# A change to a kernel

A Trainium2 kernel in Tile. Each change is traced through the code before it is run; then its result is given, and at the end why.

## The inputs

From the reference program:

~~~python
D_MODEL = 1024
BATCH = 1
SEQ = 256
DEPTH = 2
GRID_W = 64
CTX_LEN = 256
F32 = jnp.float32
HY_W = 384
HY_ORDER = 2
HY_SHORT = 3
HY_EMB = 33
HY_HID = 64
RET_HEADS = 6
RET_DH = 64
RET_W = RET_HEADS * RET_DH
RET_CHUNK = 64
ROPE_BASE = 10000.0
ML_HEADS = 4
ML_DH = 64
ML_W = ML_HEADS * ML_DH
ML_SHORT = 3
ML_CHUNK = 64
MIX_W = HY_W + RET_W + ML_W
N_BRANCH = 3
HY_OFF = 0
RET_OFF = HY_OFF + 3 * HY_W
ML_OFF = RET_OFF + 4 * RET_W
MLG_OFF = ML_OFF + 4 * ML_W
GATE_OFF = MLG_OFF + 4 * ML_HEADS
N_IN = GATE_OFF + N_BRANCH * D_MODEL
D_FF = ((8 * D_MODEL // 3 + 127) // 128) * 128
N_EXPERTS = 8
TOP_K = 2
N_DENSE = (DEPTH + 1) // 2
N_MOE = DEPTH // 2
EPS = 1e-6
kernel_name = 'hybrid_hyena_retnet_mlstm_moe_dit'
~~~

The reference program's inputs, by name, type and shape:

~~~text
x: float32 [1, 256, 1024]
c: float32 [1, 1024]
ctx: float32 [1, 256, 1024]
c_ctx: float32 [1024]
w_mod: float32 [2, 1024, 6144]
b_mod: float32 [2, 6144]
g_mix: float32 [2, 1024]
g_ffn: float32 [2, 1024]
w_in: float32 [2, 1024, 6800]
b_in: float32 [2, 6800]
hy_conv: float32 [2, 3, 1152]
hy_f1: float32 [2, 33, 64]
hy_fb1: float32 [2, 64]
hy_f2: float32 [2, 64, 64]
hy_fb2: float32 [2, 64]
hy_f3: float32 [2, 64, 1536]
hy_decay: float32 [2, 1536]
hy_skip: float32 [2, 2, 384]
ret_decay: float32 [2, 2, 6]
ml_conv: float32 [2, 3, 512]
ml_gate_bias: float32 [2, 2, 2, 4]
w_up: float32 [2, 1024, 1024]
w_out: float32 [2, 1024, 1024]
ffn_w1: float32 [1, 1024, 2816]
ffn_w3: float32 [1, 1024, 2816]
ffn_w2: float32 [1, 2816, 1024]
moe_router: float32 [1, 1024, 8]
moe_router_b: float32 [1, 8]
moe_w1: float32 [1, 8, 1024, 2816]
moe_w3: float32 [1, 8, 1024, 2816]
moe_w2: float32 [1, 8, 2816, 1024]
g_final: float32 [1024]
~~~

## The kernel

This version passes the check below. Parts that the changes do not touch are left out, as marked.

~~~python
import math
from collections import deque
from contextlib import ExitStack, contextmanager
import numpy as np
import concourse.bass as bass
import concourse.tile as tile
from concourse import mybir
from concourse._compat import with_exitstack
F32 = mybir.dt.float32
F32R = mybir.dt.float32r
BF16 = mybir.dt.bfloat16
I32 = mybir.dt.int32
# ... lines 13 to 19 left out
T = 256
# ... lines 21 to 34 left out
def m_rows():
    tiles = [g * Q + o + c0 + np.arange(P) for o in (0, 256) for c0 in (0, P) for g in range(4)]
    tiles += [g * Q + 512 + 64 * (g % 2) + np.arange(P) for g in range(4)]
    tiles += [np.concatenate([(g + 1) * Q + 512 + np.arange(64), g * Q + 640 + np.arange(64)]) for g in (0, 2)]
    return np.concatenate(tiles)
# ... lines 40 to 46 left out
    _off += KD * _w
IN_ELEMS = _off
IN_AT = {n: (w, o) for n, _, w, o in IN_CHUNKS}
BRANCHES = ((2, 768, 2), (0, 0, 3), (1, 384, 3))
MOD_PARTS = [(l, s) for l in range(2) for s in range(6) if l or s >= 2]
FF_CHUNKS = [(i * 384, 384) for i in range(7)] + [(2688, 128)]
COLS = {}
_off = 0
for _n, _w in (
    ("hv", 3), ("hx1", 3), ("hx2", 3), ("rq", 3), ("rk", 3), ("rg", 3), ("mq", 2), ("mk", 2), ("mo", 2),
    ("gate", 24), ("bmod", 48), ("gmix", 8), ("gffn", 8), ("hconv", 27), ("mconv", 12), ("skip", 6),
    ("fb1", 1), ("fb2", 1),
):
    COLS[_n] = (_off, _w)
    _off += _w
NCOL = _off
ROWS = {}
_off = 0
for _n, _w in (("rv", 384), ("mv", 256), ("mgb", 16), ("mgb2", 16), ("rdec", 12), ("hdec", 1536)):
    ROWS[_n] = (_off, _w)
    _off += _w
NROW = _off
def host_layout(inp):
    a = {k: np.asarray(v) for k, v in inp.items()}
    f = np.float32
    out = {}
    xt = np.concatenate([a["x"][0], a["ctx"][0]], 0).T
    out["xt"] = xt.reshape(KD, P, 2 * T).transpose(1, 0, 2)
    cc = np.stack([a["c"][0], a["c_ctx"]], 0)
    out["cc"] = cc.reshape(2, KD, P).transpose(2, 1, 0)
    def kblock(w, c0, n):
        k = w.shape[0] // P
        return w[:, c0:c0 + n].reshape(k, P, n).transpose(1, 0, 2).reshape(P, k * n)
    wm = a["w_mod"].reshape(2, KD, P, 6144).transpose(0, 2, 1, 3)
    out["wm0"] = np.stack([wm[0][:, :, s * 512:s * 512 + 512] for s in range(4)])
    out["wmod"] = np.stack([wm[l][:, :, s * 1024:s * 1024 + 1024] for l, s in MOD_PARTS])
    perm = [d * 8 + t * 4 + h for t in range(2) for d in range(2) for h in range(4)]
    win, wg, wout = [], [], []
    for l in range(2):
        parts = []
        for n, c0, w, _ in IN_CHUNKS:
            if n == "mv":
                w_mv = np.concatenate([a["w_in"][l][:, c0:c0 + 256], a["w_in"][l][:, 3712:3728][:, perm]], 1)
                blk = kblock(w_mv, 0, w)
            else:
                blk = kblock(a["w_in"][l], c0, w)
            parts.append(blk)
        win.append(np.concatenate(parts, 1))
        wg.append(np.concatenate([
            b for i, r0, kn in BRANCHES for j in range(4)
            for b in (kblock(a["w_in"][l], 3728 + i * 1024 + j * 256, 256),
                      kblock(a["w_up"][l][r0:r0 + kn * P], j * 256, 256))], 1))
        wout.append(np.concatenate([kblock(a["w_out"][l], j * 256, 256) for j in range(4)], 1))
    out["win"], out["wg"], out["wout"] = np.stack(win), np.stack(wg), np.stack(wout)
    def ff13(w1, w3, chunks):
        parts = []
        for c0, n in chunks:
            parts += [kblock(w1, c0, n), kblock(w3, c0, n)]
        return np.concatenate(parts, 1)
    out["ff13"] = ff13(a["ffn_w1"][0], a["ffn_w3"][0], FF_CHUNKS)
    w2 = a["ffn_w2"][0]
    out["ff2"] = np.concatenate(
        [kblock(w2[f0 * P:(f0 + fn) * P], j * 256, 256) for f0, fn in F_PARTS for j in range(4)], 1)
    steps = [np.concatenate([g * Q + o + np.arange(w) for g in range(4)]) for o, w in M_COLS]
    out["mo13"] = np.stack([np.concatenate([kblock(a[n][0, e][:, at], 0, len(at)) for at in steps for n in ("moe_w1", "moe_w3")], 1)
                            for e in range(NE)])
    rows = m_rows()
    out["mo2"] = np.stack([kblock(a["moe_w2"][0, e][rows], 0, D) for e in range(NE)])
    out["wr"] = kblock(a["moe_router"][0], 0, NE)
    cols, rows = [], []
    for l in range(2):
        b = a["b_in"][l]
        def col(v):
            return v.reshape(-1, P).T
        seg = {
            "hv": col(b[0:384]), "hx1": col(b[384:768]), "hx2": col(b[768:1152]),
            "rq": col(b[1152:1536]), "rk": col(b[1536:1920]), "rg": col(b[2304:2688]),
            "mq": col(b[2688:2944]), "mk": col(b[2944:3200]), "mo": col(b[3456:3712]),
            "gate": col(b[3728:]), "bmod": col(a["b_mod"][l]),
            "gmix": col(a["g_mix"][l]), "gffn": col(a["g_ffn"][l]),
# ... lines 127 to 133 stand in the diff
            b[1920:2304], b[3200:3456], b[3712:3728][perm],
            a["ml_gate_bias"][l].transpose(1, 0, 2).reshape(-1), a["ret_decay"][l].reshape(-1), a["hy_decay"][l]]))
    out["cols"], out["rows"] = np.stack(cols), np.stack(rows)
    out["f1"], out["f2"], out["f3"] = a["hy_f1"], a["hy_f2"], a["hy_f3"]
    out["tail"] = np.concatenate([a["g_final"], a["moe_router_b"][0]])
    b5 = np.zeros((P, 256), f)
    b5[0::32] = a["b_mod"][1][5120:].reshape(4, 256)
    out["b5"] = b5
    t = np.arange(T)
    k = np.arange(P)
    dft = []
    for odd in range(2):
        ang = np.pi * (((2 * k[None, :] + 1) * (2 * k[:, None] + odd)) % 1024) / 512.0
        dft += [np.cos(ang) / T, np.sin(ang) / T]
    ang = np.pi * (((2 * k[None, :] + 1) * (2 * k[:, None] + 1)) % 2048) / 1024.0
    cm, sm_, sg = np.cos(ang), np.sin(ang), np.where(k % 2, -1.0, 1.0)
    dft += [cm, sg[:, None] * sm_, sm_, sg[:, None] * cm]
    dft += [sm_ * sg[None, :], cm * sg[None, :]]
    out["dft"] = np.concatenate(dft, 1)
    pos = t.astype(f)
    bands = np.linspace(1e-4, 15, 16, dtype=f)
    z = (f(2.0 * np.pi) * pos / f(T))[:, None] * bands[None, :]
    tn = pos / f(T - 1)
    out["feats"] = np.concatenate([tn[:, None], np.cos(z), -np.sin(z)], -1).T
    inv = 1.0 / (10000.0 ** (np.arange(16) / 16.0))
    row, colid = t // 64, t % 64
    cos = np.zeros((64, T))
    sin = np.zeros((64, T))
    for half, ids in ((0, row), (1, colid)):
        g = ids[None, :] * inv[:, None]
        b0 = half * 32
        cos[b0:b0 + 16] = cos[b0 + 16:b0 + 32] = np.cos(g)
        sin[b0:b0 + 16] = -np.sin(g)
        sin[b0 + 16:b0 + 32] = np.sin(g)
    rope = np.concatenate([np.tile(cos, (2, 1)), np.tile(sin, (2, 1))], 1)
    p = np.arange(P)
    dl = np.arange(384)[None, :] - 128 - p[:, None]
    out["rtab"] = np.concatenate([rope, dl, np.maximum(dl, 0), np.broadcast_to(t + 1, (P, T))], 1)
    c = np.zeros((P, 8))
    for tt in range(2):
        c[:, tt] = 255 - (tt * P + p)
        c[:, 2 + tt] = tt * P + p
        c[:, 4 + tt] = -tn[tt::2]
    out["pcol"] = c
    eye = np.eye(P)
    rp = np.zeros((P, P))
    for m in range(P):
        q = m % 32
        rp[m - q + (q + 16) % 32, m] = 1.0
    le = (p[:, None] <= p[None, :]).astype(f)
    ge = (p[:, None] >= p[None, :]).astype(f)
    out["sq"] = np.stack([eye, rp, le, ge, NEG * (1 - le), NEG * (1 - ge), le - eye,
                          np.broadcast_to(p[None, :], (P, P))], 1)
    s8 = np.zeros((64, 8))
    for r in range(8):
        s8[32 * (r // 4) + r % 4, r] = 1.0
    out["sel"] = s8
    ms = np.zeros((P, 4))
    for g in range(4):
        ms[32 * g, g] = 1.0
    out["msel"] = ms
    return {k: np.ascontiguousarray(v, dtype=f) for k, v in out.items()}
N_MI = 10
FIRST = {'acp': 9, 'yp': 6, 'gtp': 4}
N_WMP = 2
SECOND = {'acp': 6, 'yp': 6, 'gtp': 2}
N_S5 = 5
N_K5 = 2
N_RO = 2
N_RA = 2
N_RM = 2
N_S3 = 6
N_R3 = 2
N_S2 = 3
N_WF2 = 3
N_WF = 5
N_WFY = 1
BANKS = {'mm': 3, 'pa': 2, 'pb': 2, 'pm': 1}
MERGE_BANKS = (('mm',), ('mm', 'pb'), ('mm', 'pa', 'pb'))
LATER = (1000, 1500, 1000, 2600, 2400, 2000, 2600, 2000, 200, 3200, 600)
FILTER_AT = 1
FFN_BANKS = ('mm', 'pb')
# ... lines 216 to 230 left out
def kernel_body(ctx: ExitStack, tc: tile.TileContext, A, out):
    nc = tc.nc
    V, S, G, PE = nc.vector, nc.scalar, nc.gpsimd, nc.tensor
    def dbg(name, ap):
        if DBG is not None and name in DBG:
            nc.sync.dma_start(DBG[name], ap)
    cst = ctx.enter_context(tc.tile_pool(name="cst", bufs=1))
    smp = ctx.enter_context(tc.tile_pool(name="smp", bufs=2))
# ... lines 239 to 245 left out
    def open_weights(st, wf=2, wh=2):
        PL["wf"] = st.enter_context(tc.tile_pool(name="wfp", bufs=wf))
        PL["wh"] = st.enter_context(tc.tile_pool(name="whp", bufs=wh))
        PL["ring"] = [("wf",), ("wh",)]
        return st
    def open_moe(st):
        for n in ("h0", "h1", "y"):
            PL[n] = st.enter_context(tc.tile_pool(name=f"ps_{n}", bufs=1, space=PSUM))
        PL["px"] = st.enter_context(tc.tile_pool(name="ps_px", bufs=2, space=PSUM))
# ... lines 255 to 258 left out
    def bank(tag, name):
        return PL[tag].tile([P, 512], F32, name=name, tag=tag)
    def mm_ps(name):
        mm_at[0] += 1
        return bank(PL["mms"][mm_at[0] % len(PL["mms"])], name)
    def px(name):
        return bank("px" if "px" in PL else "pa", name)
    def const(name, src, shape, eng=None):
        t = cst.tile(list(shape), F32, name=name, tag=name)
        (eng or nc.sync).dma_start(t, src)
# ... lines 269 to 277 left out
        at = tc.cur_priority
# ... lines 279 to 284 left out
    def raw_piece(src, n, name, ring=None, after=None):
        w = (ring or PL["wf"]).tile([P, PL["slot"]], F32, name=f"{name}_f", tag="wf")
        if after is not None:
            G.tensor_copy(w[0:1, 0:1], after[0:1, 0:1].bitcast(F32))
        nc.sync.dma_start(w[:, :n], src)
        return w[:, :n // 2], w[:, n // 2:n]
    def piece(src, n, name):
        fp, hp_ = (PL[r[count_of[0] % len(r)]] for r in PL["ring"])
        count_of[0] += 1
        w = fp.tile([P, PL["slot"]], F32, name=f"{name}_f", tag="wf")
        nc.sync.dma_start(w[:, :n], src)
        wh = hp_.tile([P, PL["slot"]], F32R, name=f"{name}_h", tag="wh")
        wl = hp_.tile([P, PL["slot"]], F32R, name=f"{name}_l", tag="wl")
# ... lines 298 to 307 left out
    def chunk(src, off, k, c, name, cuts=None):
# ... lines 309 to 311 left out
        for i, kn in enumerate(cuts):
            res.order += [(k, i) for k in range(len(res), len(res) + kn) for i in (0, 1)]
            res.order += [(k, 2) for k in range(len(res), len(res) + kn)]
            h, l = piece(src[:, off + len(res) * c: off + (len(res) + kn) * c], kn * c, f"{name}_{i}")
# ... lines 316 to 318 left out
    def two_parts(src, hi, lo):
        S.activation(hi, src, AF.Copy)
        V.tensor_sub(lo, src, hi.bitcast(F32))
# ... lines 322 to 324 left out
    def mm3(ps, ws, acts, js=slice(None)):
        for n, (k, i) in enumerate(ws.order):
            w, a = term(ws[k], acts[k], i)
            PE.matmul(ps, w[:, js], a, start=(n == 0), stop=(n == len(ws.order) - 1))
    def mmo(name, ws, acts, nj, nt, m=P):
# ... lines 330 to 336 left out
        for n, (k, i) in enumerate(ws.order):
# ... lines 338 to 343 left out
    cc = const("cc", A["cc"], [P, KD, 2])
    cols = [const("cols0", A["cols"][0], [P, NCOL]), None]
# ... lines 346 to 358 left out
    def C(l, n, i=0, w=1):
        return cols[l][:, COLS[n][0] + i: COLS[n][0] + i + w]
    def rsqrt(v, shape, name, post=1.0):
        y = smp.tile(shape, F32, name=f"{name}_y", tag=f"{name}_y")
        t = smp.tile(shape, F32, name=f"{name}_t", tag=f"{name}_t")
        hv = smp.tile(shape, F32, name=f"{name}_hv", tag=f"{name}_hv")
# ... lines 365 to 374 left out
    def log_sigmoid(x, shape, name):
        e = smp.tile(shape, F32, name=f"{name}_e", tag=f"{name}_e")
        s = smp.tile(shape, F32, name=f"{name}_s", tag=f"{name}_s")
        q = smp.tile(shape, F32, name=f"{name}_q", tag=f"{name}_q")
        r = smp.tile(shape, F32, name=f"{name}_r", tag=f"{name}_r")
# ... lines 380 to 394 left out
        modT.append(cst.tile([P, 48, 2], F32, name=f"modT{l}", tag=f"modT{l}"))
        a_mix.append(cst.tile([P, KD, 2], F32, name=f"amix{l}", tag=f"amix{l}"))
        a_ffn.append(cst.tile([P, KD, 2], F32, name=f"affn{l}", tag=f"affn{l}"))
    row5 = cst.tile([P, 256], F32, name="row5", tag="row5")
    def mod_gain(l, part, k0, n):
        for p_, gname, dst in ((1, "gmix", a_mix), (4, "gffn", a_ffn)):
            if p_ == part:
                V.scalar_tensor_tensor(dst[l][:, k0:k0 + n], modT[l][:, 8 * part + k0:8 * part + k0 + n], 1.0,
                                       C(l, gname, k0, n).unsqueeze(2).to_broadcast([P, n, 2]), op0=ALU.add, op1=ALU.mult)
    def mod_first(s, tiles):
        pm = bank("pm", f"mod0_{s}") if s % 2 else mm_ps(f"mod0_{s}")
        for k in range(KD):
            wt = tiles[k](f"wm0_{s}_{k}")
            nc.sync.dma_start(wt, A["wm0"][s, :, k])
            for g in range(4):
                PE.matmul(pm[32 * g:32 * g + 32, 0:P], sT[:, k], wt[:, g * P:g * P + P], start=(k == 0), stop=(k == KD - 1))
        rows = smp.tile([P, 256], F32, name=f"modrow{s}", tag="modrow")
        S.activation(rows[:, 0:P], pm[:, 0:P], AF.Copy)
        PE.transpose(pm[:, P:2 * P], rows[:, 0:P], ident)
        V.tensor_tensor(modT[0][:, 4 * s:4 * s + 4], pm[:, P:2 * P].rearrange("p (g r) -> p g r", g=4)[:, :, 0:2],
                        C(0, "bmod", 4 * s, 4).unsqueeze(2).to_broadcast([P, 4, 2]), op=ALU.add)
        mod_gain(0, s // 2, 4 * (s % 2), 4)
    def mod_part(l, part, ring=None, after=None, spare=()):
        pm, spare = None, list(spare)
        for k in range(KD):
            src, name = A["wmod"][MOD_PARTS.index((l, part)), :, k], f"wm{l}_{part}_{k}"
            if spare and spare[0] is None:
                spare.pop(0)
                w = raw_piece(src, 1024, name, ring)
            elif spare:
                w = [spare.pop(0)(f"{name}_{i}") for i in range(2)]
                for i in range(2):
                    nc.sync.dma_start(w[i], src[:, i * 512:i * 512 + 512])
            else:
                w = raw_piece(src, 1024, name, ring, after)
            pm = bank("pm", f"mod{l}_{part}") if pm is None else pm
# ... lines 431 to 433 left out
            if k < KD - 1:
                yield True
        rows = smp.tile([P, 256], F32, name=f"modrow{l}_{part}", tag="modrow")
        if (l, part) == (1, 5):
            nc.sync.dma_start(rows, A["b5"])
            V.tensor_tensor(row5, pm[:, 0:256], rows, op=ALU.add)
            return
        S.activation(rows, pm[:, 0:256], AF.Copy)
        for c in range(2):
            PE.transpose(pm[:, 256 + c * P:256 + c * P + P], rows[:, c * P:c * P + P], ident)
        V.tensor_tensor(modT[l][:, 8 * part:8 * part + 8].rearrange("p (g c) r -> p g c r", g=4),
                        pm[:, 256:512].rearrange("p (c g r) -> p g c r", c=2, g=4)[:, :, :, 0:2],
                        C(l, "bmod", 8 * part, 8).rearrange("p (g c) -> p g c", g=4)
                        .unsqueeze(3).to_broadcast([P, 4, 2, 2]), op=ALU.add)
        mod_gain(l, part, 0, 8)
        yield True
    layL, layR = ctx.enter_context(ExitStack()), ctx.enter_context(ExitStack())
    hlp = layL.enter_context(tc.tile_pool(name="hlp", bufs=16))
    mip = layL.enter_context(tc.tile_pool(name="mip", bufs=N_MI))
    layM = layL.enter_context(ExitStack())
    def open_merge(st, **n):
        for name, bufs in n.items():
            PL[name] = st.enter_context(tc.tile_pool(name=name, bufs=bufs))
    open_merge(layM, **FIRST)
    s5p = layR.enter_context(tc.tile_pool(name="s5p", bufs=N_S5, side="right"))
    tbp = layR.enter_context(tc.tile_pool(name="tbp", bufs=2, side="right"))
    lcp = layR.enter_context(tc.tile_pool(name="lcp", bufs=1, side="right"))
    def of(pool, tag, name, dt=F32):
        return pool.tile([P, 512], dt, name=name, tag=tag)
    def mi(name, dt=F32):
        return of(mip, "mi", name, dt)
    def ac(name, dt=F32):
        return of(PL["acp"], "acc", name, dt)
    def hl(name, dt=F32):
        return of(hlp, "hl", name, dt)
    def gt(name, dt=F32):
        return of(PL["gtp"], "gt", name, dt)
    def scratch(tag, w, bufs):
        def new(name, n=w, dt=F32):
            return s5p.tile([P, w], dt, name=name, tag=tag, bufs=bufs)[:, :n]
        return new
    s5 = scratch("s5", 512, N_S5)
    k5 = scratch("k5", 512, N_K5)
    ro = scratch("ro", 512, N_RO)
    ra = scratch("ra", 512, N_RA)
    rm = scratch("rm", 512, N_RM)
    s3 = scratch("s3", 384, N_S3)
    r3 = scratch("r3", 384, N_R3)
    s2 = scratch("s2", 256, N_S2)
    def several(new, name, n, W):
        res = []
        for i in range(n):
            if W == 512 or i % 2 == 0:
                t = new(f"{name}{i}")
            res.append(t[:, (i % 2) * 256:(i % 2) * 256 + 256] if W == 256 else t)
        return res
    sT = cst.tile([P, KD, 32], F32, name="sT", tag="sT")
    V.memset(sT, 0.0)
    tc_ = cst.tile([P, KD, 2], F32, name="tcc", tag="tcc")
    S.activation(tc_, cc, AF.Tanh, scale=0.5)
    V.tensor_scalar(tc_, tc_, 1.0, 0.5, op0=ALU.add, op1=ALU.mult)
    V.tensor_mul(sT[:, :, 0:2], tc_, cc)
    dft = lcp.tile([P, 10, P], F32, name="dft", tag="dft")
    F_AT, I_AT = ((4, 5), (6, 7)), ((4, 8), (6, 9))
    def back(t):
        return t[..., 127::-1]
    x0 = []
    def first_loads():
        nc.sync.dma_start(pcol, A["pcol"])
        for k in range(KD):
            x0.append(mi(f"x{k}"))
            nc.scalar.dma_start(x0[k], A["xt"][:, k])
        nc.sync.dma_start(sq, A["sq"][:, 0:4])
        V.tensor_copy(identb, ident)
    def more_constants():
        mk0 = s5("mk0")
        for t, src in ((mk0[:, 0:256], A["sq"][:, 4:6].rearrange("p a b -> p (a b)")),
                       (sel, A["sel"]), (wr, A["wr"].rearrange("p (k e) -> p k e", k=KD)), (msel, A["msel"]), (cols[1], A["cols"][1])):
            nc.sync.dma_start(t, src)
        V.tensor_copy(maskb, mk0[:, 0:256].rearrange("p (a b) -> p a b", a=2))
# ... lines 514 to 521 stand in the diff
        V.tensor_scalar(k, k, -12582912.0, None, op0=ALU.add)
        c1 = 6.28125
        c2 = TWO_PI - c1
        V.scalar_tensor_tensor(x, k, -c1, x, op0=ALU.mult, op1=ALU.add)
        V.scalar_tensor_tensor(x, k, -c2, x, op0=ALU.mult, op1=ALU.add)
        V.tensor_scalar(x, x, math.pi, -math.pi, op0=ALU.min, op1=ALU.max)
        S.activation(dst, x, AF.Sin)
# ... lines 529 to 537 stand in the diff
        PE.matmul(ph[:64, :T], f1, feats, start=True, stop=True)
# ... lines 539 to 565 stand in the diff
                if dr == 1 and tt == 0:
                    V.memset(w[0:1], 0.0)
                hh[dr, tt] = w
        for tt in range(2):
            pt = k5(f"fp{l}{o}{tt}", 384)
            G.tensor_add(pt, hh[0, tt], hh[1, tt])
            G.tensor_sub(hh[0, tt], hh[0, tt], hh[1, tt])
            pq.append((pt, hh[0, tt]))
        for kind in range(2):
            pk = []
            for odd in range(2):
                pk.append(bank("pa" if l else "pb", f"pk{l}{o}{kind}{odd}")[:, :384])
                PE.matmul(pk[odd], dft[:, 2 * odd + kind], pq[odd][kind], start=True, stop=True)
            ev_ = k5(f"kev{l}{o}{kind}", 384)
            S.activation(ev_, pk[0], AF.Copy)
            ev_, od_ = (v.rearrange("p (c f) -> p c f", c=3) for v in (ev_, pk[1]))
            V.tensor_add(kt[:, :, kind * 2], ev_, od_)
            if kind == 0:
                V.tensor_sub(kt[:, :, 1], ev_, od_)
            else:
                V.tensor_sub(kt[:, :, 3], od_, ev_)
        Ks[l, o] = kt
    def norm_scale(x, name):
        acc = s5(f"{name}acc")
        for k in range(KD):
            q = acc if k == 0 else s5(f"{name}sq{k}")
            S.activation(q, x[k], AF.Square)
            if 0 < k < KD - 1:
                V.tensor_add(acc, acc, q)
        for j, eng in enumerate((V, G)):
            sl = slice(j * T, j * T + T)
            eng.tensor_add(acc[:, sl], acc[:, sl], q[:, sl])
        pt = px(f"{name}ss")
        for tt in range(4):
            PE.matmul(pt[:, tt:tt + 1], acc[:, tt * P:(tt + 1) * P], ones[:, 0:1], start=True, stop=True)
        v = smp.tile([P, 4], F32, name=f"{name}v", tag="nv")
        V.tensor_scalar(v, pt[:, 0:4], 1.0 / D, EPS, op0=ALU.mult, op1=ALU.add)
        r = rsqrt(v, [P, 4], "n")
        pb = px(f"{name}rb")
        dg = s5(f"{name}dg")
        for tt in range(4):
            V.tensor_scalar(dg[:, tt * P:(tt + 1) * P], ident, r[:, tt:tt + 1], None, op0=ALU.mult)
            PE.matmul(pb[:, tt * P:(tt + 1) * P], ones, dg[:, tt * P:(tt + 1) * P], start=True, stop=True)
        rb = s5(f"{name}rbs")
        S.activation(rb, pb, AF.Copy)
        return rb, pb
    def norm_T(x, l, a, sh_part, name):
        rb, pb = rb0 if name == "n0" else norm_scale(x, name)
        hi, lo = [], []
        for k in range(KD):
            h = (s5 if name == "n0" else rm)(f"{name}h{k}")
            if name != "n0":
                a_, b_ = hl(f"{name}hi{k}", F32R), hl(f"{name}lo{k}", F32R)
                for j in range(2):
                    sl = slice(j * T, j * T + T)
                    bi = modT[l][:, sh_part * 8 + k, j:j + 1]
                    V.scalar_tensor_tensor(h[:, sl], x[k][:, sl], a[l][:, k, j:j + 1], (pb if k < FROM_PSUM else rb)[:, sl],
                                           op0=ALU.mult, op1=ALU.mult)
                    S.activation(a_[:, sl], h[:, sl], AF.Identity, bias=bi)
                    V.scalar_tensor_tensor(b_[:, sl], h[:, sl], bi, a_[:, sl].bitcast(F32), op0=ALU.add, op1=ALU.subtract)
                hi.append(a_)
                lo.append(b_)
                continue
            (G if k % 2 else V).tensor_mul(h, x[k], rb)
            for j in range(2):
                sl = slice(j * T, j * T + T)
                sc, bi = a[l][:, k, j:j + 1], modT[l][:, sh_part * 8 + k, j:j + 1]
                if j:
                    S.activation(h[:, sl], h[:, sl], AF.Identity, scale=sc, bias=bi)
                else:
                    V.tensor_scalar(h[:, sl], h[:, sl], sc, bi, op0=ALU.mult, op1=ALU.add)
            a_, b_ = two_parts(h, hl(f"{name}hi{k}", F32R), hl(f"{name}lo{k}", F32R))
            hi.append(a_)
            lo.append(b_)
        return hi, lo
    def on_act(dst, src):
        S.activation(dst, src, AF.Copy)
    XC = [{"S": on_act, "V": V.tensor_copy, "G": G.tensor_copy}[c] for c in XC_ON]
    layV, vp = ctx.enter_context(ExitStack()), None
    def layer(l, x, mixed=None, merged=None, done=None, behind=None):
# ... lines 646 to 662 left out
        vp = layV.enter_context(tc.tile_pool(name=f"vp{l}", bufs=1, side="right"))
        rows = vp.tile([P, ROWS["hdec"][0]], F32, name=f"rows{l}", tag="rows")
        nc.sync.dma_start(rows, A["rows"][l:l + 1, 0:ROWS["hdec"][0]].to_broadcast([P, ROWS["hdec"][0]]))
        def R(n):
            return rows[:, ROWS[n][0]: ROWS[n][0] + ROWS[n][1]]
        def pieces(n):
            w, off = IN_AT[n]
            return chunk(A["win"][l], off, KD, w, f"w{l}{n}")
        def product(name, ws, acts, nt, evac, m=P, ordered=False):
            nj = max(1, ws[0][0].shape[1] // P)
            if nt == 512 and not ordered:
                for j in range(nj):
                    ps = mm_ps(f"{name}{j}")
                    mm3(ps, ws, acts, slice(j * P, j * P + m))
                    evac(j, ps)
            else:
                for j, ps in enumerate(mmo(name, ws, acts, nj, nt, m)):
# ... lines 680 to 684 left out
        def proj_tok(n, evac):
# ... lines 686 to 688 left out
            banks = [mm_ps(f"u{l}{n}{b}") if b < 3 else bank("pa" if n == "mv" else "pb", f"u{l}{n}{b}") for b in range(4 // per)]
            outs = [banks[tt // per][:, (tt % per) * w:(tt % per) * w + w] for tt in range(4)]
            for m, (k, i) in enumerate(ws.order):
# ... lines 692 to 698 left out
        def conv(j, ps, cname, wname, widx, ntile, dst, nt, sc=None):
            ns = nt // T
            raw = s5p.tile([P, 2, 258], F32, name=f"raw{l}{cname}{j}", tag="raw", bufs=1)
            G.memset(raw[:, 0:ns, 0:258:257], 0.0)
            S.activation(raw[:, 0:ns, 1:257], ps[:, :nt].rearrange("p (s t) -> p s t", s=ns), AF.Identity,
                         bias=C(l, cname, j))
            o = dst[:, :nt].rearrange("p (s t) -> p s t", s=ns)
            def wc(i):
                return C(l, wname, i * ntile + widx) if sc is None else sc[:, i * ntile + widx:i * ntile + widx + 1]
# ... lines 708 to 712 left out
        def y_cut(k, src):
# ... lines 714 to 717 left out
            y[k] = two_parts(src[:, :W], *hi_lo)
# ... lines 719 to 739 left out
        for i in range(3):
            V.tensor_scalar(mcw[:, i * 4:i * 4 + 2], C(l, "mconv", i * 4, 2), 0.5, None, op0=ALU.mult)
            V.tensor_scalar(mcw[:, i * 4 + 2:i * 4 + 4], C(l, "mconv", i * 4 + 2, 2), 0.0625, None, op0=ALU.mult)
# ... lines 743 to 757 left out
        V.tensor_scalar(o5, C(l, "mo", 0, 2), 0.5, None, op0=ALU.mult)
# ... lines 759 to 768 left out
        pB = bank("pa", f"ml{l}B")
# ... lines 770 to 781 left out
        par = bank("pa", f"ml{l}ar")
        for tt in range(4):
# ... lines 784 to 790 left out
        pBL = bank("pa", f"ml{l}BL")
        for i, tt in enumerate((2, 3)):
# ... lines 793 to 795 left out
        for p0, c0 in ((0, 511), (32, T)):
            sl = slice(p0, p0 + 32)
# ... lines 798 to 803 left out
        pgl = bank("pa", f"ml{l}gl")
# ... lines 805 to 807 left out
        pgc = bank("pa", f"ml{l}gc")
        for tt in range(4):
# ... lines 810 to 824 left out
        for s in seqs:
            src = gr[:, s * T:s * T + T].unsqueeze(1).to_broadcast([64, 2, T])
            gx[s] = [gt(f"gx{l}{s}{i}", F32R)[:64] for i in range(2)]
            two_parts(src, *(t.rearrange("p (a t) -> p a t", a=2) for t in gx[s]))
# ... lines 829 to 837 left out
        def finish():
            stats(hsum.rearrange("p (g e) -> p g e", e=64), 8, f"ml{l}", 0.5)
            pt = bank("pa", f"ml{l}ot{items[0][0]}")
            for i, (s, j) in enumerate(items):
# ... lines 842 to 844 left out
            for i, (s, j) in enumerate(items):
                sl = slice(s * T, s * T + T)
                V.scalar_tensor_tensor(mo[j][:, sl], mo[j][:, sl], 1.0, pt[:, i * 256:i * 256 + 256], op0=ALU.add, op1=ALU.mult)
            items.clear()
        for j in range(2):
            nm = f"ml{l}{j}"
            ptk = bank("pa", f"{nm}kt")
            for tt in range(2):
                PE.transpose(ptk[:, tt * P:(tt + 1) * P], mk[j][:, T + tt * P:T + (tt + 1) * P], ident)
            kds = k5(f"{nm}kds")
# ... lines 855 to 859 left out
            pC = bank("pa", f"{nm}C")
# ... lines 861 to 864 left out
            cb = s3(f"{nm}Cb")
# ... lines 866 to 870 left out
            for s in seqs:
                ws = {}
                for h in range(2):
                    pS = bank("pa", f"{nm}s{s}{h}")
                    for b, (st_, tt) in enumerate(blocks):
# ... lines 876 to 878 left out
                    for dr in range(2):
                        hd = 2 * j + h
                        r = dr * 4 + hd
                        pW = bank("pa", f"{nm}w{s}{h}{dr}")
# ... lines 883 to 887 left out
                        w = s3(f"{nm}W{s}{h}{dr}")
# ... lines 889 to 894 left out
                for dr in range(2):
                    pn = bank("pa", f"{nm}n{s}{dr}")
                    for tt in range(2):
                        for h in range(2):
                            use = [b for b in range(3) if blocks[b + dr][1] == tt]
                            for i, b in enumerate(use):
                                PE.matmul(pn[:, (tt * 2 + h) * 65:(tt * 2 + h) * 65 + 65], ws[dr, h][:, b * P:(b + 1) * P],
                                          mv[:, 2 * s + blocks[b + dr][0], 2 * j + h], start=(i == 0), stop=(i == len(use) - 1))
                    nb_ = s3(f"{nm}nb{s}{dr}")
                    nv = nb_[:, :260].rearrange("p (t h e) -> p t h e", t=2, h=2)
                    if s == 0:
                        pi = bank("pa", f"{nm}i{dr}")
# ... lines 907 to 919 left out
                    ho = s2(f"{nm}ho{s}{dr}")
# ... lines 921 to 938 left out
        for which, n in enumerate(("hv", "hx1", "hx2")):
            proj(n, hy_evac(which))
        def hyena():
            groups = [[(0, c), (1, c)] for c in range(3)] if both else [[(0, 0), (0, 1)], [(0, 2)]]
            for g, blocks in enumerate(groups):
# ... lines 944 to 946 left out
                for o in range(2):
# ... lines 948 to 958 left out
                    pt = bank("pb", f"{nm}t")
# ... lines 960 to 967 left out
                    for kind in range(2):
                        pf = bank("pb", f"{nm}f{kind}")
# ... lines 970 to 987 left out
                    py = bank("pb", f"{nm}y")
# ... lines 989 to 994 left out
                    if both:
                        zov, sk = zo.rearrange("p (b n) -> p b n", b=2), C(l, "skip", o * 3 + c0)
# ... lines 997 to 1001 left out
                    else:
                        for b, (s, c) in enumerate(blocks):
                            zob, sk = zo[:, b * T:(b + 1) * T], C(l, "skip", o * 3 + c)
# ... lines 1005 to 1014 left out
        V.tensor_scalar(q8, C(l, "rq", 0, 3), 0.125, None, op0=ALU.mult)
        rg5 = smp.tile([P, 3], F32, name=f"rg5{l}", tag="rg5")
        V.tensor_scalar(rg5, C(l, "rg", 0, 3), 0.5, None, op0=ALU.mult)
# ... lines 1018 to 1022 left out
        def rk_evac(j, ps):
            S.activation(rk[j], ps, AF.Identity, bias=C(l, "rk", j))
        def rg_evac(j, ps):
            S.activation(rg[j][:, :W], ps[:, :W], AF.Tanh, scale=0.5, bias=rg5[:, j:j + 1])
            V.tensor_scalar(rg[j][:, :W], rg[j][:, :W], 1.0, None, op0=ALU.add)
            V.scalar_tensor_tensor(rg[j][:, :W], ps[:, :W], C(l, "rg", j), rg[j][:, :W], op0=ALU.add, op1=ALU.mult)
# ... lines 1029 to 1036 left out
        nc.sync.dma_start(rtab, A["rtab"])
# ... lines 1038 to 1040 left out
        for dr in range(2):
# ... lines 1042 to 1052 left out
        def retention():
            og, items = None, []
            def finish():
                n = len(items) * 256
                stats(og[:, :n].rearrange("p (g e) -> p g e", e=64), n // 64, f"ret{l}", 0.5)
                pt = bank("pa", f"ret{l}ot{items[0][0]}{items[0][1]}")
                for c0 in range(0, n, P):
                    PE.transpose(pt[:, c0:c0 + P], og[:, c0:c0 + P], ident)
                for i, (s, j) in enumerate(items):
                    sl = slice(s * T, s * T + T)
# ... lines 1063 to 1066 left out
            for j in range(3):
                nm = f"ret{l}{j}"
                for nme, t in (("q", rq[j]), ("k", rk[j])):
                    pr = bank("pa", f"{nm}r{nme}")
                    PE.matmul(pr[:, :T], rperm, t[:, :T], start=True, stop=True)
                    tm = s2(f"{nm}rt{nme}")
# ... lines 1073 to 1075 left out
                ptk = bank("pa", f"{nm}kt")
                for tt in range(2):
                    PE.transpose(ptk[:, tt * P:(tt + 1) * P], rk[j][:, T + tt * P:T + (tt + 1) * P], ident)
                kds = k5(f"{nm}kds")
# ... lines 1080 to 1083 left out
                pS = bank("pa", f"{nm}S")
# ... lines 1085 to 1088 left out
                sb = s2(f"{nm}Sb")
                G.memset(sb[:, :256], 0.0)
                sbv = sb[:, :256].rearrange("p (d e) -> p d e", d=2)
# ... lines 1092 to 1109 left out
                for s in seqs:
                    at = []
                    pas = [bank("pa", f"{nm}a{h}{s}") for h in range(2)]
                    for i, stile in enumerate((1, 0)):
# ... lines 1114 to 1117 left out
                    for h in range(2):
                        pa = pas[h]
                        a_ = ra(f"{nm}A{h}{s}")
                        V.tensor_tensor(a_[:, 0:T], pa[:, 0:T], Ms[h][:, 0:T], op=ALU.mult)
                        V.tensor_tensor(a_[:, T:512], pa[:, T:512], Ms[h][:, P:P + T], op=ALU.mult)
                        at.append(a_)
                    po = bank("pa", f"{nm}o{s}")
                    for tt in range(2):
                        ts = slice(tt * P, tt * P + P)
# ... lines 1127 to 1129 left out
                        for h in range(2):
                            mms += [(slice(tt * P + h * 64, tt * P + h * 64 + 64), at[h][:, i * T + tt * P:i * T + tt * P + P],
                                     rv[:, 2 * s + stile, (2 * j + h) * 64:(2 * j + h) * 64 + 64]) for i, stile in enumerate((1, 0))]
                        for i, (cs, a_, b_) in enumerate(mms):
# ... lines 1134 to 1148 left out
        V.tensor_scalar(gb5, C(l, "gate", 0, 24), 0.5, None, op0=ALU.mult)
# ... lines 1150 to 1152 left out
        for bi, (i, r0, kn) in enumerate(BRANCHES):
# ... lines 1154 to 1156 left out
            for jp in range(4):
                w = chunk(A["wg"][l], off, KD + kn, 256, f"wg{l}{i}{jp}", cuts=(4, 4, kn))
# ... lines 1159 to 1172 left out
        if both:
            x = []
            for k in range(KD):
                xk = mi(f"xr{k}")
                nc.sync.dma_start(xk, A["xt"][:, k])
                x.append(xk)
# ... lines 1179 to 1182 left out
        for jp in range(4):
            wo = chunk(A["wout"][l], jp * 2048, KD, 256, f"wout{l}{jp}", cuts=(4, 4))
            PL["last"] = wo[-1][0]
            def o_evac(j2, ps):
                j = jp * 2 + j2
                for s in range(W // T):
                    sl = slice(s * T, s * T + T)
# ... lines 1190 to 1195 left out
    def dense_ffn(x, then):
# ... lines 1197 to 1200 left out
        for pi, (f0, fn) in enumerate(F_PARTS):
            hh = []
            for ci in range(8):
# ... lines 1204 to 1212 left out
                for wi in range(2):
                    w = chunk(A["ff13"], 2 * KD * c0 + wi * KD * n, KD, n, f"fw{wi}{ci}")
# ... lines 1215 to 1224 left out
                    if ci == 0 and wi == 0:
                        for j, ps in enumerate(mmo("ff00", w, list(zip(hi, lo)), 3, 512)):
                            f_evac(j, ps)
                    else:
                        for j in range(n // P):
                            js = slice(j * P, (j + 1) * P)
# ... lines 1231 to 1235 left out
            for jp in range(4):
                w2 = chunk(A["ff2"], off2, fn, 256, f"fw2{f0}{jp}")
                off2 += fn * 256
                for j2, ps in enumerate(mmo(f"f2{f0}{jp}", w2, hh, 2, 512)):
                    j = jp * 2 + j2
                    for s in range(2):
                        sl = slice(s * T, s * T + T)
# ... lines 1243 to 1250 left out
    def router_weights():
        sq2 = sm.tile([P, 2, P], F32, name="sq2", tag="sq2")
        nc.gpsimd.dma_start(sq2, A["sq"][:, 6:8])
# ... lines 1254 to 1257 left out
        nc.gpsimd.dma_start(rb, A["tail"][None, D:D + NE].to_broadcast([P, NE]))
        row = sm.tile([2, 512], F32, name="row", tag="row")
        nc.gpsimd.dma_start(row, A["tail"][0:D].rearrange("(h c) -> h c", h=2))
        wra = sm.tile([P, KD, NE], F32, name="wra", tag="wra")
        V.tensor_tensor(wra, wr, a_ffn[1][:, :, 0:1].to_broadcast([P, KD, NE]), op=ALU.mult)
        pl2 = bank("pa", "plog")
# ... lines 1264 to 1268 left out
    def router_tile(k):
        if k == 0:
            router.update(plg=bank("pm", "plg"), pss=bank("pb", "mss"), q=[], xt={}, xn={})
# ... lines 1272 to 1283 left out
        for tt in range(2):
            PE.matmul(plg[:, tt * NE:(tt + 1) * NE], x[:, k % 2 * T + tt * P:k % 2 * T + tt * P + P], router["wra"][:, k],
                      start=(k == 0 and tt == 0), stop=(k == KD - 1 and tt == 1), skip_group_check=True)
        if k % 4 == 3:
            for tt in range(2):
                hf = k // 4
                pt = bank("pa", f"xt{tt}{hf}")
# ... lines 1291 to 1305 left out
    def moe(x):
# ... lines 1307 to 1322 left out
        def expert_rows(name, own):
            return A[name][bass.ds(own, 1)].rearrange("o p f -> (o p) f") if not isinstance(own, int) else A[name][own]
        def raw(src, n, name):
            if early:
                return early.popleft()
            w = PL[raws[count_of[0] % len(raws)]].tile([P, 2048], F32, name=name, tag="wf")
            count_of[0] += 1
            nc.sync.dma_start(w[:, :n], src)
# ... lines 1331 to 1334 left out
        def st(n, shape=(P, 2, NE)):
            return sm.tile(list(shape), F32, name=n, tag=n)
# ... lines 1337 to 1339 left out
        for tt in range(2):
# ... lines 1341 to 1382 left out
        with later(LATER[8]):
# ... lines 1384 to 1397 left out
            def placed(dst, src, n):
                V.tensor_tensor(prod[:, :n], big.unsqueeze(1).to_broadcast([P, n, NE, NE]),
                                src.unsqueeze(2).to_broadcast([P, n, NE, NE]), op=ALU.mult)
                V.tensor_reduce(dst, prod[:, :n], axis=AX.X, op=ALU.add)
# ... lines 1402 to 1473 left out
        def ep(name, tag, bufs, n=512, dt=F32):
# ... lines 1475 to 1495 left out
        def fetch(nm, e, nu):
# ... lines 1497 to 1507 left out
            for hf in range(2):
# ... lines 1509 to 1512 left out
                for i in range(4):
                    k, at = hf * 4 + i, slice(i * CAP, (i + 1) * CAP)
# ... lines 1515 to 1551 left out
        def scatter_last(nm, nu, pT, y, m5q):
# ... lines 1553 to 1560 left out
            for n, part in enumerate((yh, yl)):
                for tt in range(2):
                    for u in range(nu):
                        for g in range(4):
                            rows, at = slice(32 * g, 32 * g + 32), (g % 2) * 512 + tt * 256
                            PE.matmul(po[g // 2][:, at:at + 256], pT[rows, (2 * u + tt) * P:(2 * u + tt + 1) * P],
                                      part[rows, u * 256:u * 256 + 256], start=(n == 0 and u == 0 and tt == 0),
# ... lines 1568 to 1573 left out
        def gather(nm, e, nu, pos_, msk):
# ... lines 1575 to 1577 left out
            for n, (tt, part) in enumerate((tt, part) for tt in range(2) for part in range(3)):
# ... lines 1579 to 1583 left out
            for hf in range(2):
                pg = px(f"g{nm}{hf}")
                for i in range(4):
                    for n, (tt, part) in enumerate((tt, part) for tt in range(2) for part in range(3)):
# ... lines 1588 to 1615 left out
        def turn(nm, j, t, hT, NU):
# ... lines 1617 to 1627 left out
            else:
                v = lambda x, two: x[:, 0:4 * CAP].rearrange("p (u h two s) -> p two u h s", u=NU, h=2, two=2)[:, two]
                tail = hT[:, 20 * CAP:22 * CAP].rearrange("p (u h s) -> p u h s", u=NU, h=2)
                for c in range(2):
# ... lines 1632 to 1634 left out
                    hf = slice(64 * c, 64 * c + 64)
# ... lines 1636 to 1650 left out
        def hidden(nm, e, nu, gs):
            hT, off, own = ep(f"hT{nm}", "hT", 1, DFF * CAP // P), 0, expert_at(e)
            for j, (_, c) in enumerate(M_COLS):
# ... lines 1654 to 1686 left out
        def scatter(nm, e, NU, pT, y, last):
# ... lines 1688 to 1690 left out
            for g in range(4):
                for u in range(NU):
                    rows, at = slice(32 * u, 32 * u + 32), slice(g * 256, (g + 1) * 256)
                    src = y[32 * g:32 * g + 32, u * 256:u * 256 + 256]
                    S.activation(yh[rows, at], src, AF.Copy)
                    V.tensor_tensor(yl[rows, at], src, yh[rows, at].bitcast(F32), op=ALU.subtract)
# ... lines 1697 to 1699 left out
                for tt in range(2):
                    po = px(f"sc{nm}{hf}{tt}")
                    for i, part in enumerate((yh, yl)):
# ... lines 1703 to 1719 left out
        def finish(new):
# ... lines 1721 to 1724 left out
            for eng, tt, hf in ((V, 0, 0), (G, 1, 0), (V, 1, 1)):
                zg[tt, hf] = new(f"zg{tt}{hf}")
# ... lines 1727 to 1731 left out
            for tt in range(2):
                for hf in range(2):
                    sc = r[:, tt:tt + 1]
                    if (tt, hf) == (0, 1):
                        o = new("zg01")
# ... lines 1737 to 1808 left out
    tiles = [[lambda n: of(PL["acp"], "acc", n)] * 8, [lambda n: of(PL["yp"], "y", n)] * 4 + [gt] * 4]
# ... lines 1810 to 1813 left out
    for i, s in enumerate((0, 2, 1, 3)):
# ... lines 1815 to 1817 left out
        if i == 0:
            nc.sync.dma_start(dft, A["dft"].rearrange("p (a m) -> p a m", m=P))
# ... lines 1820 to 1838 left out
    def prefetch(tag, n, after=None):
        for i in range(len(ahead), len(ahead) + n):
            w = PL[tag].tile([P, 2048], F32, name=f"early{i}", tag="wf")
            if after is not None:
                G.tensor_copy(w[0:1, 0:1], after[0:1, 0:1].bitcast(F32))
            nc.sync.dma_start(w, A["mo13"][0][:, i * 2048:(i + 1) * 2048])
# ... lines 1845 to 1882 left out
def kernel(**inputs):
# ... lines 1884 to 1887 left out
    aps = {n: nc.dram_tensor(f"in_{n}_dram", a.shape, F32, kind="ExternalInput").ap() for n, a in arrays.items()}
# ... lines 1889 to 1892 left out
~~~

## The check

Each version is built for the chip and then run in the instruction-level simulator with its race detector on. The run must end, and the outputs must be finite and agree with the reference within bounds. A version can fail by a data race, a semaphore race, a deadlock, NaN or inf, wrong values, a read of memory that it has not written, or a refusal by the build. The simulator fills memory that was never written with NaN and refuses most reads of bytes that still belong to an earlier tile. Tile gives a tile its slot at its first write; tiles of one tag take their slots in the order in which the code first writes them, while other ready work may be reordered; a deadlock over slots is found when the kernel is built. The race detector takes semaphore waits and drains, with what follows from them, as order. Queue order serves between TensorE's matmuls and transposes, except in the row-tile case below; on another engine it does not order a compute instruction's write after an earlier compute instruction's read, whatever the distance. It also counts as data races, when nothing orders them, two engines on one PSUM bank and 32-partition quadrant, reads included; two matmuls from different row tiles of one tiling mode into one bank and quadrant; and two Pool instructions in which different Q7 cores both read or both write the same 16 partitions, the cores being counted from each operand's start partition. A wait on an engine's compute instruction covers its earlier compute instructions. Most reads of SBUF or PSUM bytes last written under another tensor's name are refused, padding included.

## Change 1, to the kernel above

~~~diff
--- before.py
+++ after.py
@@ -127,7 +127,7 @@
             "hconv": col(a["hy_conv"][l].reshape(-1)), "mconv": col(a["ml_conv"][l].reshape(-1)),
             "skip": col(a["hy_skip"][l].reshape(-1)),
             "fb1": np.concatenate([a["hy_fb1"][l], np.zeros(64, f)])[:, None],
-            "fb2": np.concatenate([a["hy_fb2"][l], np.zeros(64, f)])[:, None],
+            "fb2": np.concatenate([a["hy_fb2"][l], a["hy_fb2"][l]])[:, None],
         }
         cols.append(np.concatenate([seg[n] for n in COLS], 1))
         rows.append(np.concatenate([
@@ -514,8 +514,8 @@
         V.tensor_scalar(nsel, sel, -1.0, None, op0=ALU.mult)
         yield from ()
     def sin_of(dst, src, bias, name):
-        xk = k5(f"{name}x")
-        x, k = xk[:64, :T], xk[:64, T:]
+        xk, n = k5(f"{name}x"), dst.shape[0]
+        x, k = xk[:n, :T], xk[:n, T:]
         V.tensor_scalar(x, src, bias, None, op0=ALU.add)
         V.tensor_scalar(k, x, 1.0 / TWO_PI, None, op0=ALU.mult)
         V.tensor_scalar(k, k, 12582912.0, None, op0=ALU.add)
@@ -529,9 +529,9 @@
     h2s = {}
     def filter_inner(l):
         f12 = s2(f"f12_{l}")
-        f1, f2 = f12[:33, :64], f12[:64, 64:128]
+        f1, f2 = f12[:33, :64], f12[:64, 64:192]
         feats = s2(f"feats{l}")[:33, :T]
-        for t, src in ((f1, A["f1"][l]), (f2, A["f2"][l]), (feats, A["feats"])):
+        for t, src in ((f1, A["f1"][l]), (f2[:, :64], A["f2"][l]), (f2[:, 64:], A["f2"][l]), (feats, A["feats"])):
             nc.sync.dma_start(t, src)
         yield True
         ph = bank("pa" if l else "pb", f"hid1_{l}")
@@ -539,27 +539,28 @@
         h1 = s2(f"h1_{l}")[:64, :T]
         sin_of(h1, ph[:64, :T], C(l, "fb1")[:64], f"sa{l}")
         ph = bank("pa" if l else "pb", f"hid2_{l}")
-        PE.matmul(ph[:64, :T], f2, h1, start=True, stop=True)
-        h2s[l] = s2(f"h2_{l}")[:64, :T]
-        sin_of(h2s[l], ph[:64, :T], C(l, "fb2")[:64], f"sb{l}")
+        PE.matmul(ph[:, :T], f2, h1, start=True, stop=True)
+        h2s[l] = s2(f"h2_{l}")[:, :T]
+        sin_of(h2s[l], ph[:, :T], C(l, "fb2"), f"sb{l}")
     Ks = {}
     def filter_bank(l, o):
         kt = tbp.tile([P, 1536], F32, name=f"K{l}{o}", tag="K").rearrange("p (c i f) -> p c i f", c=3, i=4)
         hh, pq, loads = {}, [], []
         new = (lambda name: hl(name)[:, :384]) if l == 0 else r3
+        f = (s3 if l else new)(f"f3_{l}{o}")
         for dr in range(2):
             wa = new(f"wabs{l}{o}{dr}")
             c0 = ROWS["hdec"][0] + (2 * o + dr) * 384
             nc.sync.dma_start(wa, A["rows"][l:l + 1, c0:c0 + 384].to_broadcast([P, 384]))
-            f = new(f"f3_{l}{o}{dr}")
-            nc.sync.dma_start(f[:64], A["f3"][l, :, (2 * o + dr) * 384:(2 * o + dr + 1) * 384])
-            loads.append((wa, f))
+            nc.sync.dma_start(f[64 * dr:64 * dr + 64], A["f3"][l, :, (2 * o + dr) * 384:(2 * o + dr + 1) * 384])
+            loads.append(wa)
         yield True
-        for dr, (wa, f) in enumerate(loads):
+        for wa in loads:
             S.activation(wa, wa, AF.Abs)
-            for tt in range(2):
-                ph = bank("pa" if l else "pb", f"fh{l}{o}{dr}{tt}")
-                PE.matmul(ph[:, :384], h2s[l].rearrange("p (t two) -> p two t", two=2)[:, tt], f[:64], start=True, stop=True)
+        for tt in range(2):
+            for dr, wa in enumerate(loads):
+                ph, rows = bank("pa" if l else "pb", f"fh{l}{o}{dr}{tt}"), slice(64 * dr, 64 * dr + 64)
+                PE.matmul(ph[:, :384], h2s[l][rows].rearrange("p (t two) -> p two t", two=2)[:, tt], f[rows], start=True, stop=True)
                 w = s3(f"win{l}{o}{dr}{tt}")
                 S.activation(w, wa, AF.Exp, scale=pcol[:, 4 + tt:5 + tt])
                 V.tensor_mul(w, w, ph[:, :384])
~~~

### Trace

1. The hunks in order.
- Hunk 1: host column `fb2` holds `hy_fb2` twice (128 rows) instead of 64 values and 64 zeros.
- Hunk 2: `sin_of` slices its `k5` tile by `n = dst.shape[0]` instead of 64.
- Hunk 3: `f2` becomes `f12[:64, 64:192]` of an `s2` tile, filled by two DMAs of `A["f2"][l]`.
- Hunk 4a: the `hid2` matmul, `h2s[l]` and the second `sin_of` go to 128 partitions.
- Hunk 4b: one `f` tile per `filter_bank` call (tag `s3` for l=1, `hl` for l=0), with halves loaded by `dr`. The `Abs` loop is split off. The loops become tt outer and dr inner. The `fh` matmuls read `rows = slice(64*dr, 64*dr+64)` into banks of tag `pa` or `pb` (2 slots each).

2. `f12` layout. An `s2` tile is [128, 256]. `f1` takes columns 0:64, and the `f2` halves take 64:128 and 128:192. These are disjoint and in bounds. Each DMA moves [64, 64], the shape of the old one. The matmul reads rows 0:64, columns 64:192, and both DMAs write those under the same name first.

3. `hid2`. The stationary operand is [64, 128] and `h1` is [64, 256], so the output is [128, 256] fp32, 1 KiB of a bank, with `start=True`. Output partition m+64 uses weight column m+64, a copy of column m, so it equals partition m. The doubled `fb2` gives both halves the same bias. `NCOL` is unchanged, because `fb2` is still [128, 1].

4. `sin_of`. The first call has `dst` = `h1` [64, 256], so n=64 as before. The second has n=128: `x` is `xk[:128, :256]` and `k` is `xk[:128, 256:]`. Each is written before it is read, all operands start at partition 0, and there is one PSUM input. `h2s[l]` is written on all 128 partitions, and rows 64:128 equal rows 0:64.

5. `f` contents. For o=0, dr=0 puts columns 0:384 of `f3` into `f[0:64]`, and dr=1 puts 384:768 into `f[64:128]`. For o=1 these are 768:1152 and 1152:1536. `s3(name)` is [128, 384], and `hl(name)[:, :384]` has the same shape. The matmul for dr reads `h2s[rows]` and `f[rows]`, both starting at partition 64·dr, with K=64, M=128, N=384. The Trainium skill, TensorE: Matmul & The Clock Gate, says the row position follows the start partition of both operands, at 0/32/64/96, so 64 is legal. The product equals the old one for each (dr, tt).

6. Do two row tiles write one bank unordered? The trips are fh(0,0) rows 0:64, fh(1,0) rows 64:128, fh(0,1) rows 0:64, fh(1,1) rows 64:128. Each has its own PSUM tile. The Trainium skill, PSUM — Partial Sum Buffer, says writes from different row tiles to one bank need software order.
- With 2 slots, trips 1 and 2 take different banks unless trip 1's tile has already been released.
- Any tile that reuses a bank waits for the release of the earlier tile, and that release depends on all its accessors.
- The last accessor is `V.tensor_mul(w, w, ph[:, :384])`, which itself waited on the earlier matmul.
- A later matmul into the same bank is therefore ordered by semaphores through VectorE, whichever row tile it uses.
- `pk` and `hid` tiles are read by ScalarE or VectorE in the same way, which orders their banks too.

7. Code after the hunk. `if dr == 1 and tt == 0: V.memset(w[0:1], 0.0)` and `hh[dr, tt] = w` sit at the inner indentation and use both indices by name, so the swap does not disturb them. Both `Abs` ops now run before the loop, once per `wa`, and every `Exp` reads an absolute value.

8. `s3` slots within a call, l=0. `f` is in `hl`. The four `w` tiles take 4 of `N_S3 = 6`, and `hh[0,tt]` lives on until the `pk` matmuls. `hl` demand falls from 4 tiles to 3, out of 16. `pt` and `ev_` use `k5` as before.

9. `s3` slots within a call, l=1. The tiles are `f` plus four `w`, 5 of 6. `f` is released after trip 4's matmul. That matmul needs a `pa` bank, which is freed by trip 2's `tensor_mul`. That in turn needs only w(1,0), the third `s3` tile. Within the call no cycle forms.

10. `r3`, l=1. The old code took four tiles (wa0, f0, wa1, f1) through `N_R3 = 2`. The second pair waited until the dr=0 trips had finished. The new order needs wa0 and wa1 alive together, since trip 2 reads wa1 while trip 3 still reads wa0. That is exactly 2 tiles in 2 slots, which moving `f` to `s3` provides. A second call's `wa` loads wait for the first call's `Exp` ops. In sequential calls those come earlier in the code.

11. Does `f` held across `yield True` starve another `s3` user? For l=1, `f` now occupies an `s3` slot from its first DMA until the fourth `fh` matmul, so across the yield.
- Code interleaved at the yield has 5 slots instead of 6.
- The mLSTM block is the visible heavy user. `cb = s3(f"{nm}Cb")` is one tile, and `w = s3(f"{nm}W{s}{h}{dr}")` gives four tiles in `ws`, over h and dr.
- `nb_ = s3(...)` follows for dr=0. The `pn` matmuls for dr=0 read only `ws[0, h]`, so those two tiles are released before or without `nb_`.
- Peak demand that must be met together is `cb` plus four `ws`, which is 5. `nb_` then takes a slot freed by `ws[0, ·]`. With `f` parked, 5+1 = 6 fits exactly.
- If the filter resumed while that block held `cb` and several `ws`, its own five tiles would not fit. The old code already needed four `w` there, so the margin shrinks by one.
- The driver that calls `filter_bank(1, o)` and resumes it is left out. No cycle can be shown from the printed lines.

12. Space. No pool gains a tag or a slot, and every new tile uses an existing size. The PSUM bank count is unchanged.

13. Neighbours on the engines. The two DMAs into `f` write disjoint partition halves, and each matmul reads the half of one DMA, which Tile orders. The two `Abs` ops are in place on separate tiles. The strided `h2s[rows]` view takes its partitions from dim 0, with the stride of 2 in the free dimension. No manual wait is removed.

14. Weighing. The values are unchanged by steps 3, 5 and 7, and every new read has a writer under its own name. The riskiest new access is the `fh` matmul from rows 64:128 next to one from rows 0:64. It is closed by `ph, rows = bank(...)`, which gives each its own tile, and by `V.tensor_mul(w, w, ph[:, :384])`, which orders the reuse of a bank. The remaining risk is an `s3` slot deadlock for l=1, which is possible only under interleaving that is not printed. The forecast is a pass.

Verdict before the run: it passes the check (chance of passing: 77 in 100).

### Result

The version passed the check. It also gave the right result on a Trainium2 chip.

## Why change 1 passed

A near version deadlocked:

~~~text
DeadlockException: Deadlock detected!
Tile raw1mq1_8115 (needed by I-8116, InstMemset from kernel.py::703) is waiting for a slot of tag 'raw' of pool 's5p' (bufs=1); all of that tag's slots are held by raw1mq0_8106.
Tile wabs101_5202 (needed by I-5203, InstDMACopy from kernel.py::554) is waiting for a slot of tag 'r3' of pool 's5p' (bufs=2); all of that tag's slots are held by f3_10_5198, wabs100_5199.
Tile w1mv_2_h_7921 (needed by I-7923, InstActivation from kernel.py::320) is waiting for a slot of tag 'wh' of pool 'whp' (bufs=2); all of that tag's slots are held by w1mv_0_h_7909, w1mv_1_h_7915.
[cut]
~~~

From that version to this one:

~~~diff
--- before.py
+++ after.py
@@ -548,5 +548,5 @@
         hh, pq, loads = {}, [], []
         new = (lambda name: hl(name)[:, :384]) if l == 0 else r3
-        f = new(f"f3_{l}{o}")
+        f = (s3 if l else new)(f"f3_{l}{o}")
         for dr in range(2):
             wa = new(f"wabs{l}{o}{dr}")
~~~

The tightest place is the tag `r3`, with `N_R3 = 2`. With tt outer, both `wa` tiles of a layer-1 call are alive together and fill both slots. The line `f = (s3 if l else new)(f"f3_{l}{o}")` keeps `f` out of `r3`. In `s3`, `f` and four `w` take 5 of `N_S3 = 6`. The deciding rule is Tile's slot rule applied to this code: tiles that must be alive together cannot outnumber their tag's slots.

In the near version, `f = new(...)` makes three `r3` tiles, and the message shows `wabs101_5202` waiting on `f3_10_5198` and `wabs100_5199`. Neither holder can be released:
- `wabs100` is still read by the `Exp` of trip (dr 0, tt 1). Its `w` comes, in `s3` order, after the `w` of (dr 1, tt 0), which needs `wabs101`.
- `f3_10` is read by the fourth `fh` matmul. With `'pa': 2`, trips 2 and 3 hold both banks until their `V.tensor_mul`, and both of those lack a `w`.

The `raw` and `wh` waits are likely downstream; the message is cut.

The matmuls from rows 0:64 and rows 64:128 each get their own `bank(...)` tile, and bank reuse follows `V.tensor_mul(w, w, ph[:, :384])`. The Trainium skill, PSUM — Partial Sum Buffer, requires software order between row tiles on one bank.

The trace in hindsight. Step 10 decided it: two `wa` tiles in two `r3` slots, "which moving `f` to `s3` provides". Step 14 ranked the row-tile matmuls as riskiest and left `r3` out, though the near version failed there. Step 11 rested on left-out lines: the driver of `filter_bank`, the lifetime of `cb` and the filling of `ws`. Steps 1, 6 and 9 took two slots for `pa` and `pb` from `BANKS`, whose pool creation is not printed. The build settles the `s3` deadlock doubt of steps 11 and 14. The race detector settles step 6 for the simulator, and the chip run gave the right result.

To carry over. When a loop swap or a merged tile makes tiles of one tag live at the same time, count those that must be alive together against that tag's `bufs`. Include any tile that is held across the whole loop.
